# A change to a kernel

A Trainium2 kernel in Tile for eight cores. Each change is traced through the code before it is run; then its result is given, and at the end why.

## The inputs

From the reference program:

~~~python
D_MODEL = 1024
BATCH = 1
SEQ = 512
DEPTH = 1
DEC_BATCH = 1
DEC_SEQ = 512
PAST_LEN = 128
MEM_LEN = 256
MLA_HEADS = 8
QK_NOPE_DIM = 64
QK_ROPE_DIM = 32
V_HEAD_DIM = 64
Q_LORA_RANK = 384
KV_LORA_RANK = 256
MLA_WIDTH = MLA_HEADS * V_HEAD_DIM
FNET_GROUPS = 4
FNET_GROUP_DIM = 128
FNET_WIDTH = FNET_GROUPS * FNET_GROUP_DIM
MIX_WIDTH = MLA_WIDTH + FNET_WIDTH
IN_WIDTH = Q_LORA_RANK + KV_LORA_RANK + QK_ROPE_DIM + FNET_WIDTH
XATTN_HEADS = 4
XATTN_HEAD_DIM = D_MODEL // XATTN_HEADS
D_FF = -(-8 * D_MODEL // (3 * 256)) * 256
ROPE_BASE = 10000.0
Q_BLOCK = 128
NORM_EPS = 1e-6
kernel_name = "hymba_mla_fnet_memory_encoder"
_drawn_inputs = setup_float32
def setup_float32(seed: int = 0) -> dict:
    key = jax.random.key(0)
    ks = jax.random.split(key, 24)
    f32 = jnp.float32
    def w(k, shape, fan_in):
        return jax.random.normal(k, shape, f32) * (fan_in ** -0.5)
    def gain(k, shape):
        return 1.0 + 0.01 * jax.random.normal(k, shape, f32)
    L = DEPTH
    return {
        "x_prompt": jax.random.normal(ks[0], (BATCH, SEQ, D_MODEL), f32),
        "x_sample": jax.random.normal(ks[1], (DEC_BATCH, DEC_SEQ, D_MODEL), f32),
        "mem_prompt": jax.random.normal(ks[2], (BATCH, MEM_LEN, D_MODEL), f32),
        "mem_sample": jax.random.normal(ks[3], (DEC_BATCH, MEM_LEN, D_MODEL), f32),
        "ln_mix_g": gain(ks[4], (L, D_MODEL)),
        "w_in": w(ks[5], (L, D_MODEL, IN_WIDTH), D_MODEL),
        "q_norm_g": gain(ks[6], (L, Q_LORA_RANK)),
        "w_uq": w(ks[7], (L, Q_LORA_RANK, MLA_HEADS * (QK_NOPE_DIM + QK_ROPE_DIM)), Q_LORA_RANK),
        "kv_norm_g": gain(ks[8], (L, KV_LORA_RANK)),
        "w_ukv": w(ks[9], (L, KV_LORA_RANK, MLA_HEADS * (QK_NOPE_DIM + V_HEAD_DIM)), KV_LORA_RANK),
        "w_fnet": w(ks[10], (L, FNET_GROUPS, FNET_GROUP_DIM, FNET_GROUP_DIM), FNET_GROUP_DIM),
        "w_out": w(ks[11], (L, MIX_WIDTH, D_MODEL), MIX_WIDTH),
        "ln_x_g": gain(ks[12], (L, D_MODEL)),
        "mem_norm_g": gain(ks[13], (L, D_MODEL)),
        "w_xq": w(ks[14], (L, D_MODEL, D_MODEL), D_MODEL),
        "w_xkv": w(ks[15], (L, D_MODEL, 2 * D_MODEL), D_MODEL),
        "w_xo": w(ks[16], (L, D_MODEL, D_MODEL), D_MODEL),
        "ln_ffn_g": gain(ks[17], (L, D_MODEL)),
        "w_gate_up": w(ks[18], (L, D_MODEL, 2 * D_FF), D_MODEL),
        "w_down": w(ks[19], (L, D_FF, D_MODEL), D_FF),
        "final_norm_g": gain(ks[20], (D_MODEL,)),
    }
def setup_float32(seed=0):
    import zlib
    import numpy as np
    out = dict(_drawn_inputs(seed))
    spreads = {}
    factors = {'ln_mix_g': 8.0,
     'q_norm_g': 8.0,
     'kv_norm_g': 8.0,
     'ln_x_g': 8.0,
     'mem_norm_g': 8.0,
     'ln_ffn_g': 8.0,
     'final_norm_g': 5.908}
    for name, (base, spread) in spreads.items():
        noise = np.random.default_rng([zlib.crc32(name.encode()), seed]).standard_normal(out[name].shape)
        drawn = base * np.exp(spread * noise) if base else spread * noise
        out[name] = __import__('jax').numpy.asarray(drawn.astype(out[name].dtype))
    for name, factor in factors.items():
        out[name] = (out[name] * factor).astype(out[name].dtype)
    return out
def setup_inputs():
    return {k: jnp.asarray(v).astype(jnp.bfloat16) for k, v in setup_float32(0).items()}
~~~

## The kernel

This version passes the check below. Parts that the changes do not touch are left out, as marked.

~~~python
# ... lines 1 to 5 stand in the diff
F32 = mybir.dt.float32
F16 = mybir.dt.float16
FR = mybir.dt.float32r
ACTF = mybir.ActivationFunctionType
OP = mybir.AluOpType
AX = mybir.AxisListType
ALL = ("core_a", "core_b", "hbm")
G8 = [list(range(8))]
D, DFF = 1024, 2816
def input_shard_spec():
    return {
# ... lines 17 to 20 left out
        "w_fnet": (None, ("core_b", "hbm"), None, None),
    }
def _tables():
    inv = 1.0 / (10000.0 ** (np.arange(0, 32, 2, dtype=np.float64) / 32))
    ang = np.arange(512, dtype=np.float64)[:, None] * inv[None, :]
    cos, sin = np.cos(ang).T, np.sin(ang).T
    cos32 = np.concatenate([cos, cos])
    sin32 = np.concatenate([-sin, sin])
    sc = 96.0 ** -0.5
    qt = np.concatenate([np.ones((64, 512)), cos32, sin32]) * sc
    kt = np.concatenate([cos32, cos32, sin32, sin32])
    rope = np.stack([qt, kt], axis=1)
    rope = rope.reshape(128, 2, 8, 64).transpose(2, 0, 1, 3).reshape(8 * 128, 128)
    n = np.arange(512)
    ph = 2 * np.pi * ((n[:, None] * n[None, :]) % 512) / 512
# ... lines 36 to 51 stand in the diff
    with tc.sbuf_pool(name="w", bufs=1) as wp, tc.sbuf_pool(name="act", bufs=1) as ap, \
            tc.sbuf_pool(name="rot", bufs=2) as rp, tc.sbuf_pool(name="slots", bufs=10) as sl, \
            tc.psum_pool(name="ps", bufs=1) as pp:
        def ps(shape, dt=F32):
            return pp.tile(shape, dt, name="mm", bufs=6)
        def pst(shape, dt=F16):
            return pp.tile(shape, dt, name="tp", bufs=2)
        def slot(shape, dt=BF):
            return sl.tile(shape, dt, name="slot")
# ... lines 61 to 115 stand in the diff
        vT = wp.tile([128, 2, 8, 64], F16, name="vT")
# ... lines 117 to 133 stand in the diff
                nc.vector.tensor_reduce(ms[0:n, :], parts, AX.X, OP.add)
                nc.vector.tensor_scalar(ms[0:n, :], ms[0:n, :], 1.0 / width, 1e-6, OP.mult, OP.add)
            else:
                nc.vector.tensor_scalar(ms[0:n, :], parts, 1.0 / width, 1e-6, OP.mult, OP.add)
            r = rp.tile([128, 1], F32, name="rstd")
            nc.gpsimd.tensor_tensor(r[0:n, :], ms[0:n, :], mhalf[0:n, :], OP.pow)
            return r
# ... lines 141 to 152 stand in the diff
                nc.vector.tensor_tensor(dst[:, 1], tmp, dst[:, 0], OP.subtract)
            gm = gain("ln_mix_g")
            for j in range(2):
# ... lines 156 to 162 stand in the diff
            nc.vector.tensor_scalar(vx[:], xss[:], 1.0 / D, 1e-6, OP.mult, OP.add)
            sx = rp.tile([128, 1], F32, name="sx")
            nc.scalar.activation(sx[:], vx[:], ACTF.Sqrt)
            rx = rp.tile([128, 1], F32, name="rx")
            nc.vector.reciprocal(rx[:], sx[:])
            diag = rp.tile([128, 2, 128], F32, name="diag", bufs=1)
            nc.vector.tensor_scalar(diag[:, 0, :], ident32[:], rx[:, 0:1], None, OP.mult)
            nc.vector.tensor_scalar(diag[:, 1, :], ident32[:], vx[:, 0:1], 1e-6, OP.mult, OP.mult)
            def project(wt, c0, nb, passes):
                p = ps([128, nb, 128])
                for m in range(nb):
                    for k in range(8):
                        for a_ in range(passes):
                            nc.tensor.matmul(p[:, m, :], lhsT=wt[:, k, c0 + m * 128:c0 + (m + 1) * 128], rhs=hT[:, a_, k, :], start=(k == 0 and a_ == 0), stop=(k == 7 and a_ == passes - 1))
                return p
            pq = project(win_q, 0, 3, 2)
            bcp = ps([128, 2, 128])
            nc.tensor.matmul(bcp[:], lhsT=ones32[:], rhs=diag[:], start=True, stop=True)
# ... lines 181 to 186 stand in the diff
            mdiag = rp.tile([64, 64], F16, name="mdiag", bufs=1)
            nc.gpsimd.tensor_scalar(mdiag[:], identb[0:64, 0:64], rm[0:64, 0:1], None, OP.mult)
            wq8 = wp.tile([128, 3, 8, 128], BF, name="wq8")
            wkr = wp.tile([128, 8, 128], BF, name="wkr")
            for dst, src_, w in ((0, 256, 32), (32, 256, 32), (64, 272, 16), (80, 256, 16), (96, 272, 16), (112, 256, 16)):
                nc.gpsimd.tensor_copy(wkr[:, :, dst:dst + w], win_kv[:, :, src_:src_ + w])
# ... lines 193 to 197 left out
            def sqr(p, nb):
                sq = rp.tile([128, 3, 128], BF, name="sq")
                nc.scalar.activation(sq[:, 0:nb, :], p[:], ACTF.Square)
                return sq
            def stats(sq, nb, nm):
                s = ps([128, 128])
                for m in range(nb):
                    nc.tensor.matmul(s[:], lhsT=ones, rhs=sq[:, m, :], start=(m == 0), stop=(m == nb - 1))
                ms = rp.tile([128, 128], F32, name="lms")
                nc.vector.scalar_tensor_tensor(ms[:], s[:], 1.0 / (nb * 128), evB, OP.mult, OP.add)
                sr = rp.tile([128, 128], F32, name="lsr")
                nc.scalar.activation(sr[:], ms[:], ACTF.Sqrt)
                rr = wp.tile([128, 128], F32, name="lr_" + nm)
                nc.vector.reciprocal(rr[:], sr[:])
                return rr
            v2 = lambda t: t.rearrange("p (b t) -> p b t", b=2)
            sqq = sqr(pq, 3)
            cq = wp.tile([128, 2, 3, 128], F16, name="cq")
            ctmp = rp.tile([128, 3, 128], F32, name="ctmp")
# ... lines 217 to 222 stand in the diff
            ctmp = rp.tile([128, 3, 128], F32, name="ctmp")
            gmul(ctmp[:, 0:2], pkv[:], gain("kv_norm_g"), 128)
            krp = project(wkr, 0, 1, 2)
            rkv = stats(sqk, 2, "kv")
            nc.vector.tensor_tensor(ctmp[:, 0:2], ctmp[:, 0:2], rkv[:].unsqueeze(1).to_broadcast([128, 2, 128]), OP.mult)
# ... lines 228 to 239 stand in the diff
                for h in range(4):
                    for k in range(3):
                        for a_ in range(2):
                            nc.tensor.matmul(p[:, h, :], lhsT=wq8[:, k, 4 * j + h, :], rhs=cq[:, a_, k, :], start=(k == 0 and a_ == 0), stop=(k == 2 and a_ == 1))
                nc.vector.tensor_tensor(qsend[:, 4 * j:4 * j + 4, :], p[:], qs[:].unsqueeze(1).to_broadcast([128, 4, 128]), OP.mult)
            iq = cc.remote_dma_broadcast_einops(qr[:], qsend[:].rearrange("p s (b t) -> p s b t", b=2), remote_sem=sq_, rearrange=PB)
            kr1 = rp.tile([128, 128], F32, name="kr1", bufs=1)
            kr2 = rp.tile([128, 128], F32, name="kr2", bufs=1)
            krv = krp[:, 0, :]
            nc.vector.tensor_tensor(v2(kr1[64:128]), v2(krv[0:64]), rope[0:64, 1, :].unsqueeze(1).to_broadcast([64, 2, 64]), OP.mult)
            nc.vector.tensor_tensor(v2(kr2[64:128]), v2(krv[64:128]), rope[64:128, 1, :].unsqueeze(1).to_broadcast([64, 2, 64]), OP.mult)
            nc.gpsimd.tensor_tensor(kr1[64:128], kr1[64:128], kr2[64:128], OP.add)
            kfin = wp.tile([128, 128], FR, name="kfin")
            nc.gpsimd.tensor_tensor(kfin[64:128], kr1[64:128], rsB[64:128], OP.mult)
            ksend = a4([64, 8, 128], FR)
            vsend = a2([128, 8, 128])
            for j in range(2):
                p = ps([128, 4, 128])
                for h in range(4):
                    for k in range(2):
                        for a_ in range(2):
                            nc.tensor.matmul(p[:, h, :], lhsT=wukv[:, k, (4 * j + h) * 128:(4 * j + h + 1) * 128], rhs=ckv[:, a_, k, :], start=(k == 0 and a_ == 0), stop=(k == 1 and a_ == 1))
                nc.scalar.copy(ksend[:, 4 * j:4 * j + 4, :], p[0:64])
                gate = nc.vector.tensor_copy(vsend[64:128, 4 * j:4 * j + 4, :], p[64:128])
# ... lines 264 to 274 stand in the diff
            cc.wait_inc(sv, iv, acquire=[vT[64:128]])
            cc.wait_inc(su, iu, acquire=[ur[:]])
        def wload(nme, gate=None):
            t = [slot([128, 4, 1024]) for _ in range(2)]
            s = ins[nme][0].rearrange("(k p) n -> p k n", p=128)
            for k in range(8):
                i = ld(out=t[k // 4][:, k % 4, :], in_=s[:, k, :])
                if gate is not None:
# ... lines 283 to 289 stand in the diff
        for b in range(2):
            nc.gpsimd.tensor_copy(mT2[:, :, b], mTr[:, :, :, b * 32:b * 32 + 32].rearrange("p r k t -> p k r t"))
        kr_, vr_ = slot([128, 8, 512], F16), slot([128, 8, 512], F16)
        with tc.collective(replica_groups=G8, shared_outs=[kr_[:], vr_[:], orv[0:64], yr[:]], sems=4) as cc:
            r0, r1, so, sy = cc.sems
            kvm = a2([128, 1024])
            p = ps([128, 512])
            for k in range(8):
                nc.tensor.matmul(p[:], lhsT=wxk[:, k, :], rhs=mT2[:, k].rearrange("p b r t -> p (b r t)"), start=(k == 0), stop=(k == 7))
            nc.scalar.copy(kvm[:, 0:512], p[:])
            i0 = cc.remote_dma_broadcast_einops(kr_[:], kvm[:, 0:512], remote_sem=r0, repeat=PG)
            p = ps([128, 4, 128])
            for b in range(2):
# ... lines 303 to 309 stand in the diff
            nc.tensor.matmul(gp[:, 128:256], lhsT=sinc, rhs=wfn[:], start=True, stop=True)
            gmat = wp.tile([128, 256], F16, name="gmat")
            nc.vector.tensor_copy(gmat[:], gp[:])
            vtp = pst([128, 2, 4, 64])
            for b in range(2):
                for i in range(4):
                    nc.tensor.transpose(vtp[:, b, i, :], vT[64:128, b, 2 * i:2 * i + 2, :].rearrange("p r t -> p (r t)"), ident[64:128, 64:128])
            vtok = a2([128, 2, 4, 64])
            nc.vector.tensor_copy(vtok[:], vtp[:])
            osend = a2([64, 8, 2, 64])
            pu = a2([128, 4, 256])
            ysend = a2([128, 8, 64])
            st = {}
            its = [(b, i) for b in range(2) for i in range(4)]
            def at_s(n):
# ... lines 325 to 329 left out
                pt = rp.tile([128, 512], F16, name="pt", bufs=3)
                sm = rp.tile([128, 1], F32, name="sm", bufs=4)
                nc.scalar.activation(pt[:], sp[:], ACTF.Exp, bias=nm[:], accum_out=sm[:])
                st[n] = (pt, sm)
            def at_n(n):
                pt, sm = st[n]
                ri = rp.tile([128, 1], F32, name="ri", bufs=4)
                nc.vector.reciprocal(ri[:], sm[:])
                pn = rp.tile([128, 512], F16, name="pn", bufs=3)
                nc.vector.tensor_scalar(pn[:], pt[:], ri[:, 0:1], None, OP.mult)
                st[n] = pn
            def at_t(n):
                pn = st[n]
                tp = pst([128, 4, 128])
                for c in range(4):
                    nc.tensor.transpose(tp[:, c, :], pn[:, c * 128:(c + 1) * 128], ident)
                pT = rp.tile([128, 4, 128], F16, name="pT", bufs=3)
                (nc.vector.tensor_copy if n % 2 else nc.scalar.copy)(pT[:], tp[:])
                st[n] = pT
            def at_o(n):
                b, i = its[n]
                pT = st[n]
# ... lines 352 to 358 stand in the diff
                    t = 2 * j + i
                    nc.tensor.matmul(p[:, i, :], lhsT=ur[:, 2 * t:2 * t + 2, :].rearrange("p r t -> p (r t)"), rhs=gmat[:], start=True, stop=True)
                nc.vector.tensor_copy(pu[:, 2 * j:2 * j + 2, :], p[:])
            def four2():
                p = ps([128, 512])
                for a in range(2):
                    for t in range(4):
                        nc.tensor.matmul(p[:], lhsT=pu[:, t, a * 128:(a + 1) * 128], rhs=dft[:, t, a * 512:(a + 1) * 512], start=(a == 0 and t == 0), stop=(a == 1 and t == 3))
                nc.vector.tensor_copy(ysend[:].rearrange("p s t -> p (s t)"), p[:])
            for n in range(11):
# ... lines 369 to 378 left out
                if n == 4:
                    four2()
                    iy = cc.remote_dma_broadcast_einops(yr[:], ysend[:], remote_sem=sy, rearrange=PA)
            io = cc.remote_dma_broadcast_einops(orv[0:64], osend[:].rearrange("p s b t -> p s (b t)"), remote_sem=so, rearrange=PA)
            cc.wait_inc(r0, i0, acquire=[kr_[:]])
# ... lines 384 to 393 stand in the diff
            M = 128 if m < 2 else 96
            pair = [slot([128, 4, 1024]) for _ in range(2)]
            for r in range(0, 8, 2):
# ... lines 397 to 407 stand in the diff
        x2h = a2([128, D])
        ss2 = rp.tile([128, 2], F32, name="ss2")
        order = [4, 5, 6, 7, 0, 1, 2, 3]
        halves = [ps([128, 512]) for _ in range(2)]
        for part in range(2):
            for n in range(2):
                p = halves[n]
                cols = slice(n * 512, (n + 1) * 512)
                if part == 0:
                    nc.tensor.matmul(p[:], lhsT=identb, rhs=xt[:, cols], start=True, stop=False)
                for k in order[4 * part:4 * part + 4]:
                    nc.tensor.matmul(p[:], lhsT=(oe[:, k, :] if k < 4 else yrv[:, k - 4]), rhs=wout(k, cols), start=False, stop=(k == 3))
                if part == 1:
                    nc.scalar.copy(x2h[:, cols], p[:])
                    nc.vector.tensor_copy(x2[:, cols], p[:])
        xT = a2([128, 8, 128])
        gx = gain("ln_x_g")
        for j in range(2):
            tp = pst([128, 4, 128])
            for k in range(4):
                nc.tensor.transpose(tp[:, k, :], x2h[:, (4 * j + k) * 128:(4 * j + k + 1) * 128], ident)
            gmul(xT[:, 4 * j:4 * j + 4, :], tp[:], gx[:, 4 * j:4 * j + 4], 128)
        nc.scalar.activation(junk[:], x2h[:], ACTF.Square, accum_out=ss2[:, 0:1])
        r2 = rstd(ss2[:, 0:1], 128, D)
# ... lines 432 to 446 stand in the diff
                for b in range(2):
                    for c in range(2):
                        nc.tensor.matmul(sp[b * 64:b * 64 + 64, hh, :], lhsT=qx[:, 2 * h + c, b * 64:b * 64 + 64], rhs=kr_[:, 2 * h + c, b * 256:b * 256 + 256], start=(c == 0), stop=(c == 1))
            nm = rp.tile([128, 2], F32, name="nmx")
            nc.vector.tensor_reduce(nm[:], sp[:], AX.X, OP.max, negate=True)
            nb = rp.tile([128, 2], F32, name="nbx")
            nc.vector.tensor_scalar(nb[:], nm[:], sc2[:, 0:1], None, OP.mult)
            pt = rp.tile([128, 2, 256], F16, name="pt", bufs=3)
# ... lines 455 to 461 stand in the diff
            nc.vector.reciprocal(ri[:], sm[:])
            pn = rp.tile([128, 2, 256], F16, name="pn", bufs=3)
            for hh in range(2):
                nc.vector.tensor_scalar(pn[:, hh, :], pt[:, hh, :], ri[:, hh:hh + 1], None, OP.mult)
            tp = pst([128, 4, 128])
            for hh in range(2):
# ... lines 468 to 474 stand in the diff
                dd = 4 * j + m_
                h = dd // 2
                for b in range(2):
                    for m in range(2):
                        nc.tensor.matmul(p[:, m_, b * 64:b * 64 + 64], lhsT=vr_[:, dd, (b * 2 + m) * 128:(b * 2 + m + 1) * 128],
                                         rhs=pxT[:, h * 2 + m, b * 64:b * 64 + 64], start=(m == 0), stop=(m == 1))
            nc.scalar.copy(oxT[:, 4 * j:4 * j + 4, :], p[:])
# ... lines 482 to 552 stand in the diff
~~~

## The check

Each version is built for the chip and then run in the instruction-level simulator with its race detector on. The run must end, and the outputs must be finite and agree with the reference within bounds. A version can fail by a data race, a semaphore race, a deadlock, NaN or inf, wrong values, a read of memory that it has not written, or a refusal by the build. The simulator fills memory that was never written with NaN and refuses most reads of bytes that still belong to an earlier tile. Tile gives a tile its slot at its first write; tiles of one tag take their slots in the order in which the code first writes them, while other ready work may be reordered; a deadlock over slots is found when the kernel is built.

## Change 1, to the kernel above

~~~diff
--- before.py
+++ after.py
@@ -1,5 +1,4 @@
 import numpy as np
-import ml_dtypes
 from concourse import mybir
 import concourse.bass as bass
 BF = mybir.dt.bfloat16
@@ -36,16 +35,14 @@
     dft = np.concatenate([np.cos(ph), -np.sin(ph)], axis=1) / 256.0
     c = np.arange(128)
     pc = 2 * np.pi * ((c[:, None] * c[None, :]) % 128) / 128
-    small = np.concatenate([np.eye(128), np.cos(pc), np.sin(pc)], axis=1)
-    eye = np.concatenate([np.eye(128), np.ones((128, 128))], axis=1)
-    return rope.astype(np.float32), dft.astype(np.float16), small.astype(np.float16), eye.astype(ml_dtypes.bfloat16)
+    small = np.concatenate([np.cos(pc), np.sin(pc)], axis=1)
+    return rope.astype(np.float32), dft.astype(np.float16), small.astype(np.float16)
 def kernel(tc, ins, outs):
     nc = tc.nc
-    rope_np, dft_np, small_np, eye_np = _tables()
+    rope_np, dft_np, small_np = _tables()
     rope_d = nc.inline_tensor(rope_np, name="ropet")
     dft_d = nc.inline_tensor(dft_np, name="dftt")
     small_d = nc.inline_tensor(small_np, name="smallt")
-    eye_d = nc.inline_tensor(eye_np, name="eyet")
     pid = nc.sync.partition_id()
     PB = "R p S b t -> S p b R t"
     PA, PG = "R p S f -> S p R f", "R p f -> S p R f"
@@ -61,55 +58,76 @@
         def a4(shape, dt):
             return ap.tile(shape, dt, name="a4", bufs=5)
         def a2(shape, dt=F16):
-            return ap.tile(shape, dt, name="a2", bufs=12)
+            return ap.tile(shape, dt, name="a2", bufs=11)
         ld = nc.sync.dma_start
         def after(inst, dep):
             tc.add_manual_dep(inst.ins, dep.ins.name, mybir.DependencyInfo(mybir.DependencyClass.Sync, mybir.DependencyReason.DATA), reason="weights behind the exchange")
+        warmt = wp.tile([128, 512], BF, name="warmt")
+        nc.vector.memset(warmt[:], 1.0)
+        ones = warmt[:, 0:128]
+        identb = wp.tile([128, 128], BF, name="identb")
+        nc.gpsimd.affine_select(identb[:], ones, [[-1, 128]], OP.is_equal, 0.0, base=0, channel_multiplier=1)
+        identb = identb[:]
+        mhalf = wp.tile([128, 1], F32, name="mhalf")
+        nc.gpsimd.memset(mhalf[:], -0.5)
+        ones32 = wp.tile([128, 128], F32, name="ones32")
+        nc.gpsimd.memset(ones32[:], 1.0)
+        tiny = wp.tile([128, 1], F32, name="tiny")
+        nc.vector.memset(tiny[:], 1.0)
+        nc.scalar.activation(tiny[:], tiny[:], ACTF.Sqrt)
+        ident32 = wp.tile([128, 128], F32, name="ident32")
+        nc.vector.tensor_copy(ident32[:], identb)
+        ident = wp.tile([128, 128], F16, name="ident")
+        nc.vector.tensor_copy(ident[:], identb)
+        ident = ident[:]
+        def warm(n):
+            p = ps([128, 512])
+            for _ in range(n):
+                nc.tensor.matmul(p[:], lhsT=ones, rhs=warmt[:], start=True, stop=True)
         xt = wp.tile([128, D], BF, name="xt")
         ld(out=xt[0:64, :], in_=ins["x_prompt"][0])
         ld(out=xt[64:128, :], in_=ins["x_sample"][0])
-        graw = wp.tile([37, 128], BF, name="graw")
-        o = 0
-        goff = {}
-        for nme, k in (("ln_mix_g", 8), ("q_norm_g", 3), ("kv_norm_g", 2), ("mem_norm_g", 8), ("ln_x_g", 8), ("ln_ffn_g", 8)):
-            nc.scalar.dma_start(out=graw[o:o + k, :], in_=ins[nme][0].rearrange("(k p) -> k p", p=128))
-            goff[nme] = (o, k)
-            o += k
-        eye = wp.tile([128, 256], BF, name="eye")
-        ld(out=eye[:], in_=eye_d[:, :])
-        identb, ones = eye[:, 0:128], eye[:, 128:256]
+        graw1 = wp.tile([8, 128], BF, name="graw1")
+        ld(out=graw1[:], in_=ins["ln_mix_g"][0].rearrange("(k p) -> k p", p=128))
         w_in = ins["w_in"][0].rearrange("(k p) n -> p k n", p=128)
         win_q = slot([128, 8, 384])
         win_kv = slot([128, 8, 288])
         win_u = slot([128, 8, 512])
         for j in range(2):
             ld(out=win_q[:, 4 * j:4 * j + 4], in_=w_in[:, 4 * j:4 * j + 4, 0:384])
-        ld(out=win_kv[:], in_=w_in[:, :, 384:672])
         mt = wp.tile([64, D], BF, name="mt")
         ld(out=mt[0:32, :], in_=ins["mem_prompt"][0])
         ld(out=mt[32:64, :], in_=ins["mem_sample"][0])
-        small = wp.tile([128, 384], F16, name="small")
-        ld(out=small[:], in_=small_d[:, :])
-        ident, cosc, sinc = (small[:, i * 128:(i + 1) * 128] for i in range(3))
+        ld(out=win_kv[:], in_=w_in[:, :, 384:672])
+        graw = wp.tile([29, 128], BF, name="graw")
+        goff = {"ln_mix_g": (0, 8)}
+        o = 0
+        for nme, k in (("mem_norm_g", 8), ("q_norm_g", 3), ("kv_norm_g", 2), ("ln_x_g", 8), ("ln_ffn_g", 8)):
+            ld(out=graw[o:o + k, :], in_=ins[nme][0].rearrange("(k p) -> k p", p=128))
+            goff[nme] = (8 + o, k)
+            o += k
         wuq = slot([128, 3, 768])
         ld(out=wuq[:], in_=ins["w_uq"][0].rearrange("(k p) n -> p k n", p=128))
+        for j in range(2):
+            ld(out=win_u[:, 4 * j:4 * j + 4], in_=w_in[:, 4 * j:4 * j + 4, 672:1184])
         wukv = slot([128, 2, 1024])
         ld(out=wukv[:], in_=ins["w_ukv"][0].rearrange("(k p) n -> p k n", p=128))
         rope = wp.tile([128, 2, 64], F32, name="rope")
         ld(out=rope[:], in_=rope_d[bass.ds(pid * 128, 128), :].rearrange("p (a t) -> p a t", a=2))
-        for j in range(2):
-            ld(out=win_u[:, 4 * j:4 * j + 4], in_=w_in[:, 4 * j:4 * j + 4, 672:1184])
+        small = wp.tile([128, 256], F16, name="small")
+        ld(out=small[:], in_=small_d[:, :])
+        cosc, sinc = (small[:, i * 128:(i + 1) * 128] for i in range(2))
+        wfn = wp.tile([128, 128], BF, name="wfn")
+        ld(out=wfn[:], in_=ins["w_fnet"][0, 0])
         w_xkv = ins["w_xkv"][0].rearrange("(k p) n -> p k n", p=128)
         wxk = wp.tile([128, 8, 128], BF, name="wxk")
         wxv = wp.tile([128, 8, 128], BF, name="wxv")
-        ld(out=wxk[:], in_=w_xkv[:, :, bass.ds(pid * 128, 128)])
-        ld(out=wxv[:], in_=w_xkv[:, :, bass.ds(pid * 128 + 1024, 128)])
-        wfn = wp.tile([128, 128], BF, name="wfn")
-        ld(out=wfn[:], in_=ins["w_fnet"][0, 0])
+        gated = [ld(out=wxk[:], in_=w_xkv[:, :, bass.ds(pid * 128, 128)]),
+                 ld(out=wxv[:], in_=w_xkv[:, :, bass.ds(pid * 128 + 1024, 128)])]
         dft = slot([128, 4, 1024], F16)
         dft_s = dft_d[:, :].rearrange("(k p) n -> p k n", p=128)
         for j in range(2):
-            ld(out=dft[:, 2 * j:2 * j + 2], in_=dft_s[:, 2 * j:2 * j + 2])
+            gated.append(ld(out=dft[:, 2 * j:2 * j + 2], in_=dft_s[:, 2 * j:2 * j + 2]))
         mTr = slot([128, 8, 8, 64], F16)
         kfull = a4([128, 8, 128], FR)
         qr = a4([128, 2, 8, 64], FR)
@@ -117,17 +135,12 @@
         ur = wp.tile([128, 8, 64], F16, name="ur")
         orv = wp.tile([128, 8, 128], F16, name="orv")
         yr = wp.tile([128, 8, 64], F16, name="yr")
-        ident32 = wp.tile([128, 128], F32, name="ident32")
-        ones32 = wp.tile([128, 128], F32, name="ones32")
-        nc.gpsimd.memset(ones32[:], 1.0)
-        mhalf = wp.tile([128, 1], F32, name="mhalf")
-        nc.gpsimd.memset(mhalf[:], -0.5)
         gT = wp.tile([128, 37], F32, name="gT")
         def gain(nme):
             a, k = goff[nme]
             return gT[:, a:a + k]
         def gmul(out, src, g, n):
-            nc.vector.tensor_tensor(out, src, g.unsqueeze(2).to_broadcast([128, g.shape[1], n]), OP.mult)
+            return nc.vector.tensor_tensor(out, src, g.unsqueeze(2).to_broadcast([128, g.shape[1], n]), OP.mult)
         def rstd(parts, n, width):
             ms = rp.tile([128, 1], F32, name="ms")
             if parts.shape[1] > 1:
@@ -141,12 +154,13 @@
         junk = rp.tile([128, D], BF, name="junk", bufs=1)
         with tc.collective(replica_groups=G8, shared_outs=[mTr[:], kfull[:], vT[64:128], qr[:], ur[:]], sems=5) as cc:
             sm_, sk, sv, sq_, su = cc.sems
+            warm(13)
             xtp = pst([128, 8, 128], BF)
             for k in range(8):
                 nc.tensor.transpose(xtp[:, k, :], xt[:, k * 128:(k + 1) * 128], identb)
             gps = pst([128, 1024], BF)
-            nc.tensor.transpose(gps[:, 0:37], graw[:], identb[0:37, 0:37])
-            nc.vector.tensor_copy(gT[:], gps[:, 0:37])
+            nc.tensor.transpose(gps[:, 0:8], graw1[:], identb[0:8, 0:8])
+            nc.vector.tensor_copy(gT[:, 0:8], gps[:, 0:8])
             hT = a4([128, 2, 8, 128], F16)
             def split(tmp, dst):
                 nc.scalar.copy(dst[:, 0], tmp)
@@ -156,7 +170,6 @@
                 tmp = rp.tile([128, 4, 128], F32, name="htmp")
                 gmul(tmp[:], xtp[:, 4 * j:4 * j + 4, :], gm[:, 4 * j:4 * j + 4], 128)
                 split(tmp[:], hT[:, :, 4 * j:4 * j + 4, :])
-            nc.vector.tensor_copy(ident32[:], identb)
             xss = rp.tile([128, 1], F32, name="xss")
             nc.scalar.activation(junk[:], xt[:], ACTF.Square, accum_out=xss[:])
             vx = rp.tile([128, 1], F32, name="vx")
@@ -181,6 +194,9 @@
             bc = wp.tile([128, 2, 128], F32, name="bc")
             nc.vector.tensor_copy(bc[:], bcp[:])
             rsB, evB = bc[:, 0, :], bc[:, 1, :]
+            gps = pst([128, 1024], BF)
+            nc.tensor.transpose(gps[:, 0:29], graw[:], identb[0:29, 0:29])
+            nc.vector.tensor_copy(gT[:, 8:37], gps[:, 0:29])
             mss = rp.tile([128, 1], F32, name="mss")
             nc.scalar.activation(junk[0:64], mt[:], ACTF.Square, accum_out=mss[0:64])
             rm = rstd(mss[0:64, :], 64, D)
@@ -217,6 +233,14 @@
             gmul(ctmp[:], pq[:], gain("q_norm_g"), 128)
             split(ctmp[:], cq[:])
             pkv = project(win_kv, 0, 2, 2)
+            mps = ps([128, 8, 64])
+            for k in range(8):
+                nc.tensor.matmul(mps[:, k, :], lhsT=mt[:, k * 128:(k + 1) * 128], rhs=mdiag[:], start=True, stop=True)
+            mT = a2([128, 8, 64])
+            mgate = gmul(mT[:], mps[:], gain("mem_norm_g"), 64)
+            for g_ in gated:
+                after(g_, mgate)
+            im = cc.remote_dma_broadcast_einops(mTr[:].rearrange("p r k t -> p r (k t)"), mT[:].rearrange("p k t -> p (k t)"), remote_sem=sm_, repeat="R p f -> S p R f")
             rq = stats(sqq, 3, "q")
             sqk = sqr(pkv, 2)
             ckv = wp.tile([128, 2, 2, 128], F16, name="ckv")
@@ -228,12 +252,12 @@
             split(ctmp[:, 0:2], ckv[:])
             qs = wp.tile([128, 128], F32, name="qs")
             nc.vector.tensor_tensor(v2(qs[:]), v2(rq[:]), rope[:, 0, :].unsqueeze(1).to_broadcast([128, 2, 64]), OP.mult)
-            mps = ps([128, 8, 64])
-            for k in range(8):
-                nc.tensor.matmul(mps[:, k, :], lhsT=mt[:, k * 128:(k + 1) * 128], rhs=mdiag[:], start=True, stop=True)
-            mT = a2([128, 8, 64])
-            gmul(mT[:], mps[:], gain("mem_norm_g"), 64)
-            im = cc.remote_dma_broadcast_einops(mTr[:].rearrange("p r k t -> p r (k t)"), mT[:].rearrange("p k t -> p (k t)"), remote_sem=sm_, repeat="R p f -> S p R f")
+            p = project(win_u, 0, 4, 1)
+            usend = a2([128, 2, 4, 64])
+            for g_ in range(2):
+                nc.vector.tensor_tensor(usend[:, g_], p[:, :, g_ * 64:g_ * 64 + 64], rsB[:, g_ * 64:g_ * 64 + 64].unsqueeze(1).to_broadcast([128, 4, 64]), OP.mult)
+            nc.scalar.activation(tiny[:], tiny[:], ACTF.Exp)
+            iu = cc.remote_dma_broadcast_einops(ur[:], usend[:].rearrange("p b g t -> p (b g) t"), remote_sem=su, rearrange=PA)
             qsend = a4([128, 8, 128], FR)
             for j in range(2):
                 p = ps([128, 4, 128])
@@ -264,11 +288,6 @@
             ik = cc.remote_dma_broadcast_einops(kfull[0:64], ksend[:], remote_sem=sk, rearrange=PA)
             ik += cc.remote_dma_broadcast_einops(kfull[64:128], kfin[64:128, :], remote_sem=sk, repeat=PG)
             iv = cc.remote_dma_broadcast_einops(vT[64:128], vsend[64:128].rearrange("p s (b t) -> p s b t", b=2), remote_sem=sv, rearrange=PB)
-            p = project(win_u, 0, 4, 1)
-            usend = a2([128, 2, 4, 64])
-            for g_ in range(2):
-                nc.vector.tensor_tensor(usend[:, g_], p[:, :, g_ * 64:g_ * 64 + 64], rsB[:, g_ * 64:g_ * 64 + 64].unsqueeze(1).to_broadcast([128, 4, 64]), OP.mult)
-            iu = cc.remote_dma_broadcast_einops(ur[:], usend[:].rearrange("p b g t -> p (b g) t"), remote_sem=su, rearrange=PA)
             cc.wait_inc(sm_, im, acquire=[mTr[:]])
             cc.wait_inc(sq_, iq, acquire=[qr[:]])
             cc.wait_inc(sk, ik, acquire=[kfull[:]])
@@ -283,7 +302,6 @@
                     after(i, gate)
             return lambda k, sl_: t[k // 4][:, k % 4, sl_]
         wout = wload("w_out", gate)
-        wxq = wload("w_xq")
         wgu = wp.tile([128, 8, 2, 352], BF, name="wgu")
         wg = ins["w_gate_up"][0].rearrange("(k p) n -> p k n", p=128)
         mT2 = slot([128, 8, 2, 8, 32], F16)
@@ -303,7 +321,8 @@
                 for m in range(2):
                     for k in range(8):
                         nc.tensor.matmul(p[:, b * 2 + m, :], lhsT=mT2[:, k, b, 4 * m:4 * m + 4, :].rearrange("p r t -> p (r t)"), rhs=wxv[:, k, :], start=(k == 0), stop=(k == 7))
-            nc.scalar.copy(kvm[:, 512:1024], p[:].rearrange("p a d -> p (a d)"))
+            kvg = nc.scalar.copy(kvm[:, 512:1024], p[:].rearrange("p a d -> p (a d)"))
+            wxq = wload("w_xq", kvg)
             i1 = cc.remote_dma_broadcast_einops(vr_[:], kvm[:, 512:1024], remote_sem=r1, repeat=PG)
             gp = ps([128, 256])
             nc.tensor.matmul(gp[:, 0:128], lhsT=cosc, rhs=wfn[:], start=True, stop=True)
@@ -352,7 +371,7 @@
                 op_ = ps([64, 128])
                 for c in range(4):
                     nc.tensor.matmul(op_[:], lhsT=vtok[:, b, c, :], rhs=pT[:, c, :], start=(c == 0), stop=(c == 3))
-                nc.scalar.copy(osend[:, 2 * i:2 * i + 2, b, :], op_[:].rearrange("p (s t) -> p s t", s=2))
+                st["o"] = nc.scalar.copy(osend[:, 2 * i:2 * i + 2, b, :], op_[:].rearrange("p (s t) -> p s t", s=2))
             def four1(j):
                 p = ps([128, 2, 256])
                 for i in range(2):
@@ -384,10 +403,11 @@
             cc.wait_inc(r1, i1, acquire=[vr_[:]])
             cc.wait_inc(sy, iy, acquire=[yr[:]])
             cc.wait_inc(so, io, acquire=[orv[0:64]])
-        wxo = wload("w_xo")
+        wxo = wload("w_xo", st["o"])
         for a in range(2):
             for j in range(2):
-                ld(out=wgu[:, 4 * j:4 * j + 4, a, :], in_=wg[:, 4 * j:4 * j + 4, bass.ds(pid * 352 + a * DFF, 352)])
+                i_ = ld(out=wgu[:, 4 * j:4 * j + 4, a, :], in_=wg[:, 4 * j:4 * j + 4, bass.ds(pid * 352 + a * DFF, 352)])
+                after(i_, st["o"])
         wdr = ins["w_down"][0].rearrange("(r x) n -> x r n", x=352)
         wdt = []
         for m in range(3):
@@ -397,11 +417,12 @@
                 ld(out=pair[r // 4][0:M, r % 4:r % 4 + 2, :], in_=wdr[m * 128:m * 128 + M, r:r + 2, :])
             wdt.append(pair)
         gfin = wp.tile([128, D], BF, name="gfin")
-        ld(out=gfin[:], in_=ins["final_norm_g"][:].unsqueeze(0).to_broadcast([128, D]))
+        i_ = ld(out=gfin[:], in_=ins["final_norm_g"][:].unsqueeze(0).to_broadcast([128, D]))
+        after(i_, st["o"])
         yrv = a2([128, 4, 128])
         nc.gpsimd.tensor_copy(yrv[:].rearrange("p g (b t) -> p g b t", b=2), yr[:].rearrange("p (b g) t -> p g b t", b=2))
+        ov = orv[0:64].rearrange("p (j two) t -> p j two t", two=2)
         oe = a2([128, 4, 128])
-        ov = orv[0:64].rearrange("p (j two) t -> p j two t", two=2)
         nc.vector.tensor_copy(oe[0:64], ov[:, :, 0, :])
         nc.vector.tensor_copy(oe[64:128], ov[:, :, 1, :])
         x2 = a4([128, D], F32)
@@ -432,15 +453,15 @@
         sc2 = rp.tile([128, 1], F32, name="sc2")
         nc.vector.tensor_scalar(sc2[:], r2[:], 1.0 / 16, None, OP.mult)
         qx = a2([128, 8, 128])
-        for j in range(2):
-            p = ps([128, 4, 128])
-            for m in range(4):
+        pxT = a2([128, 8, 128])
+        oxT = a2([128, 8, 128])
+        sts = {}
+        qp = [ps([128, 4, 128]) for _ in range(2)]
+        def xq(j, m0, m1):
+            for m in range(m0, m1):
                 for k in range(8):
-                    nc.tensor.matmul(p[:, m, :], lhsT=wxq(k, slice((4 * j + m) * 128, (4 * j + m + 1) * 128)), rhs=xT[:, k, :], start=(k == 0), stop=(k == 7))
-            nc.scalar.copy(qx[:, 4 * j:4 * j + 4, :], p[:])
-        pxT = a2([128, 8, 128])
-        sts = []
-        for j in range(2):
+                    nc.tensor.matmul(qp[j][:, m, :], lhsT=wxq(k, slice((4 * j + m) * 128, (4 * j + m + 1) * 128)), rhs=xT[:, k, :], start=(k == 0), stop=(k == 7))
+        def xs(j):
             sp = ps([128, 2, 256])
             for hh in range(2):
                 h = 2 * j + hh
@@ -455,7 +476,17 @@
             sm = rp.tile([128, 2], F32, name="smx")
             for hh in range(2):
                 nc.scalar.activation(pt[:, hh, :], sp[:, hh, :], ACTF.Exp, bias=nb[:, hh:hh + 1], scale=sc2[:, 0:1], accum_out=sm[:, hh:hh + 1])
-            sts.append((pt, sm))
+            sts[j] = (pt, sm)
+        xq(0, 0, 4)
+        nc.scalar.copy(qx[:, 0:4, :], qp[0][:])
+        xq(1, 0, 2)
+        xs(0)
+        xq(1, 2, 4)
+        nc.vector.tensor_copy(qx[:, 4:8, :], qp[1][:])
+        warm(2)
+        xs(1)
+        nc.scalar.activation(tiny[:], tiny[:], ACTF.Silu)
+        warm(4)
         for j in range(2):
             pt, sm = sts[j]
             ri = rp.tile([128, 2], F32, name="rix")
@@ -468,7 +499,6 @@
                 for m in range(2):
                     nc.tensor.transpose(tp[:, hh * 2 + m, :], pn[:, hh, m * 128:(m + 1) * 128], ident)
             nc.vector.tensor_copy(pxT[:, 4 * j:4 * j + 4, :], tp[:])
-        oxT = a2([128, 8, 128])
         for j in range(2):
             p = ps([128, 4, 128])
             for m_ in range(4):
@@ -482,71 +512,120 @@
         x3 = a4([128, D], F32)
         x3h = a2([128, D])
         ss3 = rp.tile([128, 2], F32, name="ss3")
-        halves = [ps([128, 512]) for _ in range(2)]
-        for n in range(2):
-            p = halves[n]
-            cols = slice(n * 512, (n + 1) * 512)
-            for k in range(8):
-                nc.tensor.matmul(p[:], lhsT=oxT[:, k, :], rhs=wxo(k, cols), start=(k == 0), stop=(k == 7))
-            nc.vector.tensor_tensor(x3[:, cols], p[:], x2[:, cols], OP.add)
-            nc.scalar.activation(junk[:, cols], x3[:, cols], ACTF.Square, accum_out=ss3[:, n:n + 1])
-            nc.vector.tensor_copy(x3h[:, cols], x3[:, cols])
-        xg = [slot([128, 8, 8, 64], F16) for _ in range(2)]
-        arv = [wp.tile([128, 8, 128], F16, name=f"arv{m}") for m in range(3)]
-        with tc.collective(replica_groups=G8, shared_outs=[xg[0][:], xg[1][:], arv[0][:], arv[1][:], arv[2][0:96]], sems=5) as cc:
+        xg = [slot([128, 2, 8, 4, 64], F16) for _ in range(2)]
+        arv = [wp.tile([128, 3, 8, 64], F16, name=f"arv{b}") for b in range(2)]
+        rsg = wp.tile([128, 8, 128], F32, name="rsg")
+        MB = (128, 128, 96)
+        with tc.collective(replica_groups=G8, shared_outs=[xg[0][:], xg[1][:], rsg[:], arv[0][:], arv[1][:]], sems=8) as cc:
+            fT = a2([128, 2, 2, 4, 64])
+            gf = gain("ln_ffn_g")
+            xinc = {}
+            for n in range(2):
+                p = ps([128, 512])
+                cols = slice(n * 512, (n + 1) * 512)
+                for k in range(8):
+                    nc.tensor.matmul(p[:], lhsT=oxT[:, k, :], rhs=wxo(k, cols), start=(k == 0), stop=(k == 7))
+                nc.vector.tensor_tensor(x3h[:, cols], p[:], x2[:, cols], OP.add)
+                tp = pst([128, 4, 128])
+                for k in range(4):
+                    nc.tensor.transpose(tp[:, k, :], x3h[:, (4 * n + k) * 128:(4 * n + k + 1) * 128], ident)
+                for b in range(2):
+                    gmul(fT[:, n, b], tp[:, :, b * 64:b * 64 + 64], gf[:, 4 * n:4 * n + 4], 64)
+                    xinc[b, n] = cc.remote_dma_broadcast_einops(xg[b][:, n].rearrange("p r k t -> p r (k t)"), fT[:, n, b].rearrange("p k t -> p (k t)"), remote_sem=cc.sems[2 * n + b], repeat=PG)
+                nc.vector.tensor_tensor(x3[:, cols], p[:], x2[:, cols], OP.add)
+                nc.scalar.activation(junk[:, cols], x3h[:, cols], ACTF.Square, accum_out=ss3[:, n:n + 1])
             r3 = rstd(ss3[:], 128, D)
-            d3 = rp.tile([128, 128], F16, name="d3", bufs=1)
-            nc.vector.tensor_scalar(d3[:], ident, r3[:, 0:1], None, OP.mult)
-            fT = a2([128, 2, 8, 64])
-            gf = gain("ln_ffn_g")
-            incs = []
-            for b in range(2):
+            d3 = rp.tile([128, 128], F32, name="d3", bufs=1)
+            nc.vector.tensor_scalar(d3[:], ident32[:], r3[:, 0:1], None, OP.mult)
+            rp_ = pst([128, 128], F32)
+            nc.tensor.matmul(rp_[:], lhsT=ones32[:], rhs=d3[:], start=True, stop=True)
+            rs3 = wp.tile([128, 128], F32, name="rs3")
+            nc.scalar.copy(rs3[:], rp_[:])
+            ir = cc.remote_dma_broadcast_einops(rsg[:], rs3[:], remote_sem=cc.sems[4], repeat=PG)
+            warm(8)
+            for n in range(2):
+                for b in range(2):
+                    cc.wait_inc(cc.sems[2 * n + b], xinc[b, n], acquire=[xg[b][:, n]])
+            cc.wait_inc(cc.sems[4], ir, acquire=[rsg[:]])
+            def gu_mm(b, m, kh, pair):
+                M = MB[m]
+                for a in range(2):
+                    for k in range(4 * kh, 4 * kh + 4):
+                        nc.tensor.matmul(pair[a][0:M], lhsT=wgu[:, k, a, m * 128:m * 128 + M], rhs=xg[b][:, kh, :, k % 4, :], start=(k == 0), stop=(k == 7))
+            ainc = [[], []]
+            def gu_out(b, m, pair):
+                M = MB[m]
+                rs = rsg[0:M, :, b * 64:b * 64 + 64]
+                gn = rp.tile([128, 8, 64], F16, name="gn", bufs=2)
+                nc.vector.tensor_tensor(gn[0:M], pair[0][0:M], rs, OP.mult)
+                sg = rp.tile([128, 8, 64], F16, name="sg", bufs=2)
+                nc.scalar.activation(sg[0:M], gn[0:M], ACTF.Silu)
+                nc.gpsimd.tensor_tensor(sg[0:M], sg[0:M], rs, OP.mult)
+                asend = a2([128, 8, 64])
+                nc.vector.tensor_tensor(asend[0:M], pair[1][0:M], sg[0:M], OP.mult)
+                sem = 5 if b == 0 else (6 if m < 2 else 7)
+                ainc[b].append(cc.remote_dma_broadcast_einops(arv[b][0:M, m], asend[0:M], remote_sem=cc.sems[sem], rearrange=PA))
+            def new_pair():
+                return [ps([128, 8, 64]) for _ in range(2)]
+            pairs = [new_pair() for _ in range(3)]
+            for kh in range(2):
+                for m in range(3):
+                    gu_mm(0, m, kh, pairs[m])
+                    if kh == 1:
+                        gu_out(0, m, pairs[m])
+            def gu1(m):
+                pair = new_pair()
+                for kh in range(2):
+                    gu_mm(1, m, kh, pair)
+                gu_out(1, m, pair)
+            def down(b):
                 p = ps([128, 8, 64])
-                for k in range(8):
-                    nc.tensor.matmul(p[:, k, :], lhsT=x3h[:, k * 128:(k + 1) * 128], rhs=d3[:, b * 64:b * 64 + 64], start=True, stop=True)
-                gmul(fT[:, b], p[:], gf, 64)
-                incs.append(cc.remote_dma_broadcast_einops(xg[b][:].rearrange("p r k t -> p r (k t)"), fT[:, b].rearrange("p k t -> p (k t)"), remote_sem=cc.sems[b], repeat=PG))
-            for b in range(2):
-                cc.wait_inc(cc.sems[b], incs[b], acquire=[xg[b][:]])
-            incs = []
-            for m in range(3):
-                M = 128 if m < 2 else 96
-                asend = a2([128, 8, 2, 64])
-                for b in range(2):
-                    pg, pu_ = ps([128, 8, 64]), ps([128, 8, 64])
-                    for a, p in ((0, pg), (1, pu_)):
-                        for k in range(8):
-                            nc.tensor.matmul(p[0:M], lhsT=wgu[:, k, a, m * 128:m * 128 + M], rhs=xg[b][:, :, k, :], start=(k == 0), stop=(k == 7))
-                    sg = rp.tile([128, 8, 64], F16, name="sg", bufs=2)
-                    nc.scalar.activation(sg[0:M], pg[0:M], ACTF.Silu)
-                    nc.vector.tensor_tensor(asend[0:M, :, b, :], pu_[0:M], sg[0:M], OP.mult)
-                incs.append(cc.remote_dma_broadcast_einops(arv[m][0:M], asend[0:M].rearrange("p s b t -> p s (b t)"), remote_sem=cc.sems[2 + m], rearrange=PA))
-            for m in range(3):
-                M = 128 if m < 2 else 96
-                cc.wait_inc(cc.sems[2 + m], incs[m], acquire=[arv[m][0:M]])
+                for m in range(3):
+                    M = MB[m]
+                    for d in range(8):
+                        for r in range(8):
+                            nc.tensor.matmul(p[:, d, :], lhsT=wdt[m][r // 4][0:M, r % 4, d * 128:(d + 1) * 128], rhs=arv[b][0:M, m, r, :],
+                                             start=(m == 0 and r == 0 and d == 0), stop=(m == 2 and r == 7), skip_group_check=True)
+                return p
+            gu1(0)
+            cc.wait_inc(cc.sems[5], sum(ainc[0]), acquire=[arv[0][:]])
+            gu1(1)
+            dn0 = down(0)
+            gu1(2)
+            cc.wait_inc(cc.sems[6], sum(ainc[1][0:2]), acquire=[arv[1][:, 0:2]])
+            cc.wait_inc(cc.sems[7], ainc[1][2], acquire=[arv[1][:, 2]])
         ya = [slot([128, 8, 512]) for _ in range(2)]
+        x4 = a4([128, D], F32)
+        ss4 = rp.tile([128, 2], F32, name="ss4")
+        yo = a2([128, D], BF)
         with tc.collective(replica_groups=G8, shared_outs=[ya[0][:], ya[1][:]], sems=2) as cc:
-            dps = [ps([128, 512]) for _ in range(2)]
-            for m in range(3):
-                M = 128 if m < 2 else 96
-                for r in range(8):
-                    for n in range(2):
-                        nc.tensor.matmul(dps[n][:], lhsT=arv[m][0:M, r, :], rhs=wdt[m][r // 4][0:M, r % 4, n * 512:(n + 1) * 512], start=(m == 0 and r == 0), stop=(m == 2 and r == 7))
-            x4 = a4([128, D], F32)
-            ss4 = rp.tile([128, 2], F32, name="ss4")
+            def tail(b, p):
+                q = slice(b * 64, b * 64 + 64)
+                dT = a2([128, 8, 64])
+                nc.scalar.copy(dT[:], p[:])
+                tp = pst([128, 1024])
+                for d in range(8):
+                    nc.tensor.transpose(tp[q, d * 128:(d + 1) * 128], dT[:, d, :], ident)
+                for n in range(2):
+                    cols = slice(n * 512, (n + 1) * 512)
+                    nc.vector.tensor_tensor(x4[q, cols], tp[q, cols], x3[q, cols], OP.add)
+                    nc.scalar.activation(junk[q, cols], x4[q, cols], ACTF.Square, accum_out=ss4[q, n:n + 1])
+                ms = rp.tile([128, 1], F32, name="ms")
+                nc.vector.tensor_reduce(ms[q], ss4[q], AX.X, OP.add)
+                nc.vector.tensor_scalar(ms[q], ms[q], 1.0 / D, 1e-6, OP.mult, OP.add)
+                r = rp.tile([128, 1], F32, name="rstd")
+                nc.gpsimd.tensor_tensor(r[q], ms[q], mhalf[q], OP.pow)
+                inc = 0
+                for n in range(2):
+                    cols = slice(n * 512, (n + 1) * 512)
+                    nc.vector.scalar_tensor_tensor(yo[q, cols], x4[q, cols], r[q, 0:1], gfin[q, cols], OP.mult, OP.mult)
+                    inc += cc.remote_dma_broadcast_einops(ya[n][q], yo[q, cols], remote_sem=cc.sems[b], repeat=PG)
+                return inc
+            i0 = tail(0, dn0)
+            dn1 = down(1)
+            cc.wait_inc(cc.sems[0], i0, acquire=[ya[0][0:64], ya[1][0:64]])
+            i1 = tail(1, dn1)
+            cc.wait_inc(cc.sems[1], i1, acquire=[ya[0][64:128], ya[1][64:128]])
+        for b in range(2):
             for n in range(2):
-                cols = slice(n * 512, (n + 1) * 512)
-                nc.vector.tensor_tensor(x4[:, cols], dps[n][:], x3[:, cols], OP.add)
-                nc.scalar.activation(junk[:, cols], x4[:, cols], ACTF.Square, accum_out=ss4[:, n:n + 1])
-            r = rstd(ss4[:], 128, D)
-            yo = a2([128, D], BF)
-            incs = []
-            for n in range(2):
-                cols = slice(n * 512, (n + 1) * 512)
-                nc.vector.scalar_tensor_tensor(yo[:, cols], x4[:, cols], r[:, 0:1], gfin[:, cols], OP.mult, OP.mult)
-                incs.append(cc.remote_dma_broadcast_einops(ya[n][:], yo[:, cols], remote_sem=cc.sems[n], repeat=PG))
-            for n in range(2):
-                cc.wait_inc(cc.sems[n], incs[n], acquire=[ya[n][:]])
-        for n in range(2):
-            for b in range(2):
                 ld(out=outs[b][0].rearrange("(r p) n -> p r n", p=64)[:, :, n * 512:(n + 1) * 512], in_=ya[n][b * 64:b * 64 + 64])
~~~

### Trace

1. The hunks in order.
- The constants table loses its identity and ones columns. `small` becomes [128,256] and `eye_d` goes.
- `a2` goes from 12 buffers to 11. `warmt`, `identb`, `ident`, `ident32` and `tiny` are built on chip, and `warm(n)` writes one `mm` bank.
- Gains arrive as `graw1` [8,128] and `graw` [29,128]. Loads are reordered, and `wxk`, `wxv` and `dft` are collected in `gated`.
- `gT` is filled in two parts. The mem and `win_u` sections move earlier, with `gated` tied to `mgate`.
- `wxq`, `wxo`, `wgu` and `gfin` loads are gated by `kvg` or `st["o"]`. `wdt` is not.
- Cross attention interleaves `xq` and `xs`.
- The FFN exchange becomes `xg` [128,2,8,4,64], `rsg`, and `arv` [128,3,8,64] per b, with 8 semaphores.
- The down projection is transposed, with a per-b tail and 2 semaphores.

2. Identities. `affine_select(identb[:], ones, [[-1, 128]], OP.is_equal, 0.0, base=0, channel_multiplier=1)` evaluates p - j. It keeps 1.0 at p = j and writes 0 elsewhere. Its input is filled by `nc.vector.memset(warmt[:], 1.0)`. `ident32` and `ident` are copies made before any reader. `tiny` goes 1, sqrt 1, exp 2.718, silu about 2.55: finite and memset first.

3. Gains. `graw` rows are mem 0-7, q 8-10, kv 11-12, x 13-20, ffn 21-28, 29 in all. `goff` adds 8, so columns are 8-36. `gT[:, 0:8]` is written before `gain("ln_mix_g")`, and `gT[:, 8:37]` before the q, kv and mem gains are read. Both transposes match in shape with `identb[0:8, 0:8]` and `identb[0:29, 0:29]`.

4. Does gating early loads on a later instruction close a cycle? `after(g_, mgate)` makes the `wxk`, `wxv` and `dft` loads wait for the mT multiply. That multiply reads `mps` and `gT`. `mps` reads `mt` and `mdiag`, whose loads and producers involve none of the gated tiles. The data graph has no cycle. On the load queue, `mt`, `graw`, `win_kv`, `rope`, `small` and `wfn` precede the gated entries, and the next loads are `wout`, needed much later.

5. Slot order is a harder form of that question. `dft` precedes `mTr` in tag `slot`. `kfull` and `qr` share `a4` with `hT`, and `mps` follows `pq` in tag `mm`. If entering the collective counted as one first write of all shared outputs, a chain could run `dft`, `mTr`, `hT`, `pq`, `mps`, `mgate`, `dft`. The first printed write of `mTr` is the `im` broadcast, which reads `mT` and so follows `mgate`. `kfull` and `qr` are first written by `ik` and `iq`, also after `hT`. On the printed writes the chain does not form. How entry is modelled is not printed, so a residual risk stays.

6. `slot`, 10 buffers. Order: win_q, win_kv, wuq, win_u, wukv, dft, mTr, wout x2, mT2 (10), kr_, vr_, wxq x2, wxo x2, wdt x6, xg x2, ya x2. The five projection weights and `mTr` supply kr_, vr_ and wxq, then wxo. After mT2 and dft end, wdt takes two. `wout` frees two after x2, and `wxq` frees two after `xq(1, 2, 4)`. kr_ and vr_ end before the third collective and serve xg. The ten are then wdt 6, xg 2, wxo 2, and wxo ends before ya. It closes.

7. `a2`, 11 buffers: mT, usend, vsend, kvm, vtok, pu, osend, ysend, yrv, oe, x2h, then xT, qx, pxT, oxT, x3h, fT, six asend, dT, yo, dT. xT needs mT's slot, long sent. In the third collective oxT, x3h, fT and six asend make 9. `a4`: x2, x3, x4 follow five finished tiles.

8. SBUF bytes. Slots 81920, a4 20480, a2 22528: 124928. The `w` pool, with wgu 11264, wq8 6144, arv 6144, rsg 4096, the 2048-byte tiles and the small ones, comes to about 57312. The `rot` pool, with pt, pn and pT 9216, htmp 4096, ctmp 3072, junk 2048, sg and gn 4096 and the rest, comes to about 30144. The total is 212384 against about 212,800. It fits by about 400 bytes, unless the omitted lines allocate more. A twelfth `a2` buffer would not fit.

9. PSUM. `mm` 6 and `tp` 2 use eight banks. Three pairs take all six; `gu1(0)` takes pair 0's banks after `gu_out(0, 0, ...)` reads them. `dn0` then holds one bank while `gu1(2)` takes two. `tp[128,1024]` in F16 is 2048 bytes, one bank.

10. Interleaved attention. `xs(0)` reads qx 0-3, copied from `qp[0]`. `xs(1)` reads 4-7, copied after `xq(1, 2, 4)`. Each m group in `qp[1]` ends before the next start, which by the Trainium skill's PSUM page clears bits, not data.

11. FFN exchange. `fT[:, n, b]` is [128,4,64], sent into `xg[b][:, n]` [128,8,4,64], on semaphore 2n+b: 0, 2, 1, 3 for (b,n) = (0,0), (0,1), (1,0), (1,1) as 2n+b gives 0, 2, 1, 3. Semaphore 4 carries `rsg`. Reads use `xg[b][:, kh, :, k % 4, :]`, k = 0, 4, 7 giving (0,0), (1,0), (1,3): the channel order of `wgu`. `rs3[p,t]` is r3[t] through the ones matmul, so `rsg[0:M, :, b*64...]` lines up with (rank, token). Gate is scaled before Silu, and silu is scaled again by rs before it meets the raw up product. The algebra equals the old one. F16 values stay in the hundreds.

12. Activations. Semaphore 5 takes three sends and waits for `sum(ainc[0])`; 6 takes m = 0, 1 and waits for both; 7 takes m = 2. No wait can be met by another group's increments. `arv` partitions 96-127 of m = 2 stay unwritten. The matmul reads `arv[b][0:M, m, r, :]` with M = 96, so they are not read.

13. Down projection. Only (m,r,d) = (0,0,0) has start. d = 1, r = 0 then finds clear bits. The Trainium skill's PSUM page states that `first_mm` clears the whole bank over the written quadrants and that a later matmul overwrites where clear and adds where set. Output covers all 128 partitions, so four quadrants are cleared. Matmuls complete in program order per its TensorE page. The last, (2,7,7), adds. Weight row m*128+p of rank r meets `arv` rank r.

14. Tail. `dT[:, d, :]` [128,64] transposes to [64,128] at partitions 0 or 64, a legal column tile. `x4`, `x3`, `ss4`, `r`, `gfin` and `yo` all use the same q. VectorE takes one PSUM input. GpSimd touches only SBUF. `ya` halves are acquired under separate semaphores, and the outputs read both after both waits.

15. Weighing. No certain fault was found. The riskiest new access is `down` accumulating eight regions under one start, closed by `start=(m == 0 and r == 0 and d == 0)` and the whole-bank clear. Residual risks are the backward gate of step 5 and the thin space margin of step 8. A pass is forecast.

Verdict before the run: it passes the check (chance of passing: 77 in 100).

### Result

The version deadlocked.

~~~text
concourse.bass_interp.DeadlockException: Deadlock detected!
Core 0, ins I-160, InstDMACopy from kernel.py::125 deadlocked waiting for instruction I-354, InstTensorTensor from kernel.py::143 to complete in instruction I-160
Core 0, ins I-161, InstDMACopy from kernel.py::126 deadlocked waiting for instruction I-354, InstTensorTensor from kernel.py::143 to complete in instruction I-161
Core 0, ins I-161, InstDMACopy from kernel.py::126 deadlocked waiting for instruction I-160, InstDMACopy from kernel.py::125 to start in instruction I-161
Core 0, ins I-163, InstDMACopy from kernel.py::130 deadlocked waiting for instruction I-354, InstTensorTensor from kernel.py::143 to complete in instruction I-163
Core 0, ins I-164, InstDMACopy from kernel.py::130 deadlocked waiting for instruction I-354, InstTensorTensor from kernel.py::143 to complete in instruction I-164
Core 0, ins I-175, InstRemoteDMABroadcastHostgenTriggerAnt from kernel.py::155 deadlocked waiting for instruction I-163, InstDMACopy from kernel.py::130 to start in instruction I-175
Core 0, ins I-206, InstTensorCopy from kernel.py::166 deadlocked waiting for instruction I-175, InstRemoteDMABroadcastHostgenTriggerAnt from kernel.py::155 to start in instruction I-206
Core 0, ins I-207, InstTensorTensor from kernel.py::167 deadlocked waiting for instruction I-206, InstTensorCopy from kernel.py::166 to complete in instruction I-207
Core 0, ins I-207, InstTensorTensor from kernel.py::167 deadlocked waiting for instruction I-175, InstRemoteDMABroadcastHostgenTriggerAnt from kernel.py::155 to start in instruction I-207
Core 0, ins I-210, InstTensorCopy from concourse/kern
~~~

## Trying a fix

Step 5 named this chain: dft loads I-163/I-164 await mgate I-354; entry I-175 counts as first write of mTr, kfull and qr, so awaits I-163; hT writes I-206/I-207 await I-175. Gated loads must follow entry. The message is cut at I-210.

~~~diff
--- before.py
+++ after.py
@@ -123,10 +123,6 @@
         wxk = wp.tile([128, 8, 128], BF, name="wxk")
         wxv = wp.tile([128, 8, 128], BF, name="wxv")
-        gated = [ld(out=wxk[:], in_=w_xkv[:, :, bass.ds(pid * 128, 128)]),
-                 ld(out=wxv[:], in_=w_xkv[:, :, bass.ds(pid * 128 + 1024, 128)])]
         dft = slot([128, 4, 1024], F16)
         dft_s = dft_d[:, :].rearrange("(k p) n -> p k n", p=128)
-        for j in range(2):
-            gated.append(ld(out=dft[:, 2 * j:2 * j + 2], in_=dft_s[:, 2 * j:2 * j + 2]))
         mTr = slot([128, 8, 8, 64], F16)
         kfull = a4([128, 8, 128], FR)
@@ -239,4 +235,8 @@
             mT = a2([128, 8, 64])
             mgate = gmul(mT[:], mps[:], gain("mem_norm_g"), 64)
+            gated = [ld(out=wxk[:], in_=w_xkv[:, :, bass.ds(pid * 128, 128)]),
+                     ld(out=wxv[:], in_=w_xkv[:, :, bass.ds(pid * 128 + 1024, 128)])]
+            for j in range(2):
+                gated.append(ld(out=dft[:, 2 * j:2 * j + 2], in_=dft_s[:, 2 * j:2 * j + 2]))
             for g_ in gated:
                 after(g_, mgate)
~~~

With the four gated loads written after mgate, entry takes mTr's slot without dft, hT can be written, and the gate points only backwards in the code. The slot count stays ten through mT2, and space is unchanged. Later entries wait only on earlier weight loads. The remaining risk is a second fault in the rewritten FFN exchange or tail, which this deadlock hid; a pass is more likely than not. Chance of passing: 68 in 100.

The patched version passed the check.

The run confirms that moving the gated loads below `mgate` removes the deadlock; it was not run on a chip. The patch cures the fault for the check and keeps the gate. It gives up nothing of the change: the gate on `mgate` already kept those loads behind entry. "Gated loads must follow entry" is too broad: I-175 names only a `dft` load, and `wxk` and `wxv` share no tag. "Later entries wait only on earlier weight loads" is false: `kr_` follows the copied `mT2` in tag `slot`. Leaving the `dft` loads ungated might also serve; no run tried that.

## Why change 1 failed

The rule comes from the message: the trigger issued at collective entry claims the `shared_outs` tiles, so it keeps their place in the slot order of their tags, and everything written later in those tags stands behind it. The message is cut before the leg from `hT` to `mgate`; the code gives it: `project` reads `hT` to write `pq`, `mps` follows `pq` in tag `mm`, and the multiply named `mgate` reads `mps`. In the kernel before the change `dft` also preceded `mTr` in tag `slot`, but its loads had no gate, so nothing led from them back to `hT`.

On a chip. The build stops while the instructions are being ordered, so no program exists and nothing reaches a chip.

The trace in hindsight. Step 5 went wrong. It wrote out the chain, then dismissed it with "The first printed write of `mTr` is the `im` broadcast". It treated entering the collective as claiming nothing, although it noted that the model of entry was not printed.

The line `with tc.collective(replica_groups=G8, shared_outs=[mTr[:], kfull[:], ...` stands before `hT = a4(...)`. Peers push into those buffers, so entry must have their slots before any peer may send. Read that way, the printed order already gives the cycle.

Step 4's "The data graph has no cycle" holds for data alone and leaves out slot order. Step 15 then reduced the chain to a residual risk.

The gain columns of step 3 and the semaphore counts of step 12 hold. The byte total in step 8 adds up, and the patched version keeps the same pools.

To carry over. When a load is tied to a later instruction, check whether its tile precedes a `shared_outs` tile in the same tag. Count the collective's entry as the claim on every shared output, then follow the later tiles of those tags to the gating instruction.
